# A change to a kernel

A Trainium2 kernel in raw Bass. Each change is traced through the code before it is run; then its result is given, and at the end why.

## The inputs

From the reference program:

~~~python
D_MODEL = 2048
BATCH = 1
SEQ = 256
DEPTH = 2
GRID_W = 64
CTX_LEN = 256
N_MIXERS = 2
MIXER_MLA = 0
MIXER_FOURIER = 1
N_MLA_LAYERS = (DEPTH + 1) // 2
N_FNO_LAYERS = DEPTH // 2
N_HEADS = 16
Q_LORA = 512
KV_LORA = 512
QK_NOPE = 128
QK_ROPE = 64
V_DIM = 128
ROPE_BASE = 10000.0
Q_BLOCK = 128
SM_SCALE = (QK_NOPE + QK_ROPE) ** -0.5
FNO_GROUPS = 8
FNO_GROUP_DIM = D_MODEL // FNO_GROUPS
D_FF = 5632
CONV_W = 3
NORM_EPS = 1e-6
N_MOD = 6
kernel_name = "hybrid_mla_fnet_convffn_dit"
_drawn_inputs = setup_inputs
def setup_inputs(seed: int = 0) -> dict:
    key = jax.random.key(seed)
    ks = jax.random.split(key, 20)
    nrm = jax.random.normal
    f32 = jnp.float32
    D = D_MODEL
    return {
        "x": nrm(ks[0], (BATCH, SEQ, D), f32),
        "c": nrm(ks[1], (BATCH, D), f32),
        "ctx": nrm(ks[2], (BATCH, CTX_LEN, D), f32),
        "c_ctx": nrm(ks[3], (D,), f32),
        "ada_w": nrm(ks[4], (DEPTH, D, N_MOD * D), f32) * D ** -0.5,
        "ada_b": nrm(ks[5], (DEPTH, N_MOD * D), f32) * 0.02,
        "norm1_g": 1.0 + 0.02 * nrm(ks[6], (DEPTH, D), f32),
        "norm2_g": 1.0 + 0.02 * nrm(ks[7], (DEPTH, D), f32),
        "mla_w_dqkv": nrm(ks[8], (N_MLA_LAYERS, D, Q_LORA + KV_LORA + QK_ROPE), f32) * D ** -0.5,
        "mla_q_norm_g": 1.0 + 0.02 * nrm(ks[9], (N_MLA_LAYERS, Q_LORA), f32),
        "mla_kv_norm_g": 1.0 + 0.02 * nrm(ks[10], (N_MLA_LAYERS, KV_LORA), f32),
        "mla_w_uq": nrm(ks[11], (N_MLA_LAYERS, Q_LORA, N_HEADS * (QK_NOPE + QK_ROPE)), f32) * Q_LORA ** -0.5,
        "mla_w_ukv": nrm(ks[12], (N_MLA_LAYERS, KV_LORA, N_HEADS * (QK_NOPE + V_DIM)), f32) * KV_LORA ** -0.5,
        "mla_w_o": nrm(ks[13], (N_MLA_LAYERS, N_HEADS * V_DIM, D), f32) * (N_HEADS * V_DIM) ** -0.5,
        "fno_w": nrm(ks[14], (N_FNO_LAYERS, D, D), f32) * D ** -0.5,
        "ffn_w_up": nrm(ks[15], (DEPTH, D, 2 * D_FF), f32) * D ** -0.5,
        "ffn_conv_w": nrm(ks[16], (DEPTH, CONV_W, 2 * D_FF), f32) * CONV_W ** -0.5,
        "ffn_conv_b": nrm(ks[17], (DEPTH, 2 * D_FF), f32) * 0.02,
        "ffn_w_down": nrm(ks[18], (DEPTH, D_FF, D), f32) * D_FF ** -0.5,
        "final_norm_g": 1.0 + 0.02 * nrm(ks[19], (D,), f32),
    }
def setup_inputs(seed=0):
    import zlib
    import numpy as np
    out = dict(_drawn_inputs(seed))
    spreads = {}
    factors = {'norm1_g': 6.941,
     'norm2_g': 2.841,
     'mla_q_norm_g': 8.0,
     'mla_kv_norm_g': 8.0,
     'ffn_conv_b': 3.589,
     'final_norm_g': 2.922}
    for name, (base, spread) in spreads.items():
        noise = np.random.default_rng([zlib.crc32(name.encode()), seed]).standard_normal(out[name].shape)
        drawn = base * np.exp(spread * noise) if base else spread * noise
        out[name] = __import__('jax').numpy.asarray(drawn.astype(out[name].dtype))
    for name, factor in factors.items():
        out[name] = (out[name] * factor).astype(out[name].dtype)
    return out
~~~

## The kernel

This version passes the check below. Parts that the changes do not touch are left out, as marked.

~~~python
from contextlib import ExitStack
import numpy as np
import concourse.bass as bass
from concourse import mybir
P = 128
D = 2048
KT = D // P
SEQ = 256
NTOK = 2 * SEQ
HEADS = 16
LORA = 512
LT = LORA // P
ROPE = 64
VD = 128
SM_SCALE = (128 + ROPE) ** -0.5
# ... lines 16 to 19 left out
UNIT = P
CH = 8 * UNIT
RING = 4
EARLY_RING = 2 * RING
GRID_W = 64
# ... lines 25 to 40 stand in the diff
C_HEAD = N_PRO
N_HEAD = 2 * HEADS
C_WO = C_HEAD + N_HEAD
C_FFN0 = C_WO + 2 * KT
N_FFN = FT * 4 + FT * KT // 8
C_FNO = C_FFN0 + N_FFN
C_FFN1 = C_FNO + 2 * KT
N_CHUNKS = C_FFN1 + N_FFN
SH1, SC1, G1, SH2, SC2, G2 = range(6)
ADA_BLOCKS = [(G1, 1), (SC2, 1), (SH2, 1), (G2, 2), (6 + SC1, 2), (6 + SH2, 1), (6 + SC2, 1), (6 + G2, 1)]
B_DQKV, B_HEADS, B_WO, B_UP0, B_DOWN0, B_PART0, B_FNO, B_UP1 = range(8)
ADA_AT = [0]
# ... lines 53 to 59 stand in the diff
    es = ExitStack()
    with es:
        base = -(-nc.sbuf_base // 64) * 64
        room = nc.sbuf_usable_end - base
        es.enter_context(nc.sbuf_tensor("arena", [P, (room - 64) // 4], f32))
        cursor = [0]
        def at(name, shape, dtype, offset):
            return nc.alloc_sbuf_tensor_at(name, shape, dtype, offset=base + offset)
        def place(name, shape, dtype=f32):
            offset = cursor[0]
            cursor[0] += -(-4 * int(np.prod(shape[1:])) // 32) * 32
            assert cursor[0] <= room - 64, (name, cursor[0], room)
            return at(name, shape, dtype, offset)
        x = place("x", [P, KT, SEQ])
        h_hi = place("h_hi", [P, KT, SEQ], f32r)
        h_at = cursor[0]
        h_lo = place("h_lo", [P, KT, SEQ], f32r)
        h_pre = at("h_pre", [P, KT, SEQ], f32, h_at)
        cursor[0] += 32
        early = at("early", [P, EARLY_RING, CH], f32, cursor[0])
        raw = place("raw", [P, RING, CH])
# ... lines 81 to 86 stand in the diff
        sq = place("sq", [P, NTOK])
        sqt_at = cursor[0]
        sqt = place("sqt", [P, 2, SEQ])
        cq_sq = at("cq_sq", [P, LT, SEQ], f32, rs_at + 4 * NTOK)
        conv_at = cursor[0]
        conv_s = place("conv_s", [P, 2 * FT, 4])
        const_s = place("const_s", [P, 2, P])
        mod = place("mod", [P, 12, KT])
        mod_c = place("mod_c", [P, 2, KT])
# ... lines 96 to 98 left out
        scl = place("scl", [P, 5, KT])
# ... lines 100 to 105 left out
        rinv = place("rinv", [P, 2])
        warm = place("warm", [P, 1])
        ident, ones = const_s[:, 0, :], const_s[:, 1, :]
        phase_at = cursor[0]
        ckv_hi = place("ckv_hi", [P, LT, NTOK], f32r)
# ... lines 111 to 122 stand in the diff
        kn_hi = place("kn_hi", [P, 2, NTOK], f32r)
        kn_lo = place("kn_lo", [P, 2, NTOK], f32r)
        v_hi = place("v_hi", [P, 2, 4, 2 * VD], f32r)
        v_lo = place("v_lo", [P, 2, 4, 2 * VD], f32r)
        qr_hi = place("qr_hi", [P, 2, SEQ], f32r)
        qr_lo = place("qr_lo", [P, 2, SEQ], f32r)
        pt_at = cursor[0]
# ... lines 130 to 135 left out
        hc_hi = at("hc_hi", [P, KT, SEQ], f32r, heads_at)
        ctx_sq = at("ctx_sq", [P, KT, SEQ], f32, heads_at)
        hc_lo = at("hc_lo", [P, KT, SEQ], f32r, heads_at + 4 * KT * SEQ)
        ctx_s = at("ctx_s", [P, KT, SEQ], f32, heads_at + 4 * KT * SEQ)
# ... lines 140 to 146 left out
        cursor[0] = phase_at
# ... lines 148 to 152 left out
        cursor[0] = phase_at
        ab_hi = place("ab_hi", [P, 2, 2, 2 * SEQ], f32r)
        cursor[0] = phase_at + 4 * PARTS[1] * SEQ
        dft_hi = place("dft_hi", [P, 2, 3 * SEQ], f32r)
        o = cursor[0]
        dft_lo = place("dft_lo", [P, 2, 3 * SEQ], f32r)
        dft_s = at("dft_s", [P, 2, 3 * SEQ], f32, o)
        assert cursor[0] <= phase_at + 4 * PARTS[0] * SEQ
        ab_lo = place("ab_lo", [P, 2, 2, 2 * SEQ], f32r)
        f_hi = place("f_hi", [P, KT, SEQ], f32r)
        f_lo = place("f_lo", [P, KT, SEQ], f32r)
        bank = [es.enter_context(nc.psum_tensor(f"bank{i}", [P, 512], f32)) for i in range(8)]
        sem = lambda name: es.enter_context(nc.semaphore(name))
# ... lines 166 to 173 stand in the diff
        rows_out, rows_turned = sem("rows_out"), sem("rows_turned")
        acc_cleared, ada_summed, mod_done, scl_done = (
# ... lines 176 to 182 stand in the diff
            sem("kr_taken"), sem("kr_rot"), sem("kr_step"), sem("kr_hi_done"), sem("kr_ready"), sem("kr_zero"))
        tile_done, tile_taken, y_done, y_free = sem("tile_done"), sem("tile_taken"), sem("y_done"), sem("y_free")
        proj_done, proj_taken, kq_hi, v_hi_done, rope_step, qr_hi_done, qr_ready = (
            sem(n) for n in ("proj_done", "proj_taken", "kq_hi", "v_hi_done", "rope_step", "qr_hi_done", "qr_ready"))
        s_done, mx_done, negmax_done, exp_done, rinv_done, diag_done = (
            sem(n) for n in ("s_done", "mx_done", "negmax_done", "exp_done", "rinv_done", "diag_done"))
        t_done, pt_hi_done, pt_ready, o_done, o_hi_done, o_taken = (
            sem(n) for n in ("t_done", "pt_hi_done", "pt_ready", "o_done", "o_hi_done", "o_taken"))
        mid_done, left_done, silu_done, gated, a_hi_done, a_ready = (
            sem(n) for n in ("mid_done", "left_done", "silu_done", "gated", "a_hi_done", "a_ready"))
        dft_hi_done, dft_ready, ab_done, ab_hi_done, ab_ready, f_hi_done = (
            sem(n) for n in ("dft_hi_done", "dft_ready", "ab_done", "ab_hi_done", "ab_ready", "f_hi_done"))
# ... lines 195 to 205 left out
        def row(t, i):
            return one(t[:, bass.ds(i, 1), :])
        def source(c):
            return early[:, c % EARLY_RING, :] if c < C_RAW else raw[:, c % RING, :]
        def early_bank(g, e):
# ... lines 211 to 219 stand in the diff
            return 3 + 2 * n
        def head_chunk(n):
            return C_HEAD + 3 + 2 * n
        B_K, B_Q, B_V, B_R = 0, 1, (2, 0), 2
        block = es.enter_context(nc.Block())
        @block.sync
        def _(sp):
            def load_chunk(c, slot):
                sp.dma_start(raw[:, slot, :], one(weights[bass.ds(c, 1), :, :].rearrange("o p n -> p o n")))\
                    .then_inc(raw_in[slot], 16)
            def load_early(c):
                sp.dma_start(early[:, c % EARLY_RING, :], weights[c, :, :]).then_inc(early_in[c % EARLY_RING], 16)
            def follow_split(c, slot):
                if isinstance(c, int) and c + RING >= N_CHUNKS:
                    return
                sp.wait_ge(lo_done, c + 1)
                load_chunk(c + RING, slot)
            def follow_ada(a, slot):
                if isinstance(a, int) and a + RING >= N_ADA:
                    return
                sp.wait_ge(ada_used, a + 1)
                sp.dma_start(ada[:, slot, :], one(ada_late[bass.ds(a + RING, 1), :, :].rearrange("o p n -> p o n")))\
# ... lines 242 to 254 stand in the diff
            sp.dma_start(bias_s[:, :, :], ada_b).then_inc(small_in, 16)
            sp.dma_start(rope_s[:, :], rope).then_inc(small_in, 16)
# ... lines 257 to 262 stand in the diff
            for s in range(RING):
                sp.wait_ge(lo_done, C_RAW - RING + s + 1)
                sp.dma_start(ada[:, s, :], ada_late[s, :, :]).then_inc(ada_in[s], 16)
            for c in range(C_RAW, C_HEAD + 7):
                follow_split(c, c % RING)
# ... lines 268 to 276 left out
            sp.wait_ge(t_done, 2 * HEADS)
            sp.dma_start(conv_s[:, :, :], conv[0]).then_inc(conv_in, 16)
# ... lines 279 to 285 left out
            def ffn(c0, layer):
# ... lines 287 to 314 left out
                if layer == 0:
                    sp.wait_ge(chunk_used, c2)
                    sp.dma_start(dft_s[:, :, :], dft).then_inc(dft_in, 16)
# ... lines 318 to 324 left out
            sp.wait_ge(tile_taken, T_DFT)
            sp.dma_start(conv_s[:, :, :], conv[1]).then_inc(conv_in, 16)
            square(C_FNO, B_FNO)
            ffn(C_FFN1, 1)
            for q in range(4):
                sp.wait_ge(pre_done, H_OUT + 4 * (q + 1))
                sp.dma_start(outT[:, 4 * q:4 * q + 4, :], h_pre[:, 4 * q:4 * q + 4, :]).then_inc(stored, 16)
            sp.wait_ge(stored, 64)
        @block.gpsimd
        def _(pool):
            def residual_squares(Y0, round_, after):
                pool.wait_ge(*after)
                t0, a0 = KT * round_, SQ_ADDS * round_
                def square_of(m, s):
                    pool.wait_ge(y_free, 2 + Y0 + m + 1)
                    xm = row(x, m)
                    pool.tensor_tensor(sqt[:, s, :], xm, xm, ALU.mult).then_inc(sqt_done, 1)
                def add(m, s):
                    pool.wait_ge(sqt_done, t0 + m + 1)
                    pool.wait_ge(sq_done, a0 + m)
                    pool.tensor_tensor(sq[:, 0:SEQ], sq[:, 0:SEQ], sqt[:, s, :], ALU.add).then_inc(sq_done, 1)
# ... lines 346 to 359 left out
        def _(act):
            def split(c, rounds):
                slot = rounds % RING
                act.wait_ge(raw_in[slot], 4 * (c - slot) + 16 - 4 * C_RAW)
                act.wait_ge(chunk_used, c - RING + 1)
                act.copy(w_hi[:, slot, :], raw[:, slot, :]).then_inc(hi_done, 1)
            act.wait_ge(cond_in, 16)
            act.activation(silu_c[:, :, :], cond_s[:, :, :], ACT.Silu).then_inc(silu_c_done, 1)
            act.wait_ge(silu_c_done, 1)
            act.copy(silu_s[:, :, 0:2], silu_c[:, :, :]).then_inc(silu_split, 1)
            def std(k, cols):
                act.wait_ge(var_done, k)
                act.activation(rstd[:, 0:cols], rstd[:, 0:cols], ACT.Sqrt).then_inc(std_done, 1)
            def split_early(c):
                if c < C_RAW:
                    act.wait_ge(early_in[c % EARLY_RING], 16 * (c // EARLY_RING + 1))
                else:
                    act.wait_ge(raw_in[c % RING], 4 * (c - C_RAW - c % RING) + 16)
                if c >= RING:
                    act.wait_ge(chunk_used, c - RING + 1)
# ... lines 380 to 386 stand in the diff
                act.wait_ge(chunk_used, C_OF["ada", g, KT - 1] + 1)
                for e in range(2):
# ... lines 389 to 421 stand in the diff
                    act.copy(kr_hi[0:ROPE, 0, :], kro[0:ROPE, :]).then_inc(kr_hi_done, 1)
                    act.copy(kr_hi[ROPE:P, 1, :], kro[ROPE:P, :]).then_inc(kr_hi_done, 1)
                if kind == "cq" and (g, k) == (2, 1):
                    std(2, NTOK)
            def cq_square(t):
                act.wait_ge(chunk_used, C_OF["cq", t, 1] + 1)
                act.activation(cq_sq[:, t, :], cq_bank(t), ACT.Square).then_inc(lat_sq, 1)
            cq_square(0)
            cq_square(1)
            for m in range(LT):
                act.wait_ge(lat_pre, m + 1)
                act.copy(ckv_hi[:, m, :], ckv[:, m, :]).then_inc(lat_hi, 1)
# ... lines 434 to 440 left out
            for m in range(LT):
                act.wait_ge(lat_pre, LT + m + 1)
                act.copy(cq_hi[:, m, :], cq[:, m, :]).then_inc(lat_hi, 1)
# ... lines 444 to 448 left out
            def kq_evac(buf, n_proj, c):
                act.wait_ge(proj_done, n_proj)
                act.copy(kn_hi[:, buf, :], bank[B_K][:, :]).then_inc(kq_hi, 1)
                act.wait_ge(chunk_used, c + 1)
                act.copy(qn_hi[:, buf, :], bank[B_Q][:, 0:SEQ]).then_inc(kq_hi, 1)
            def qr_evac(p, buf):
                act.wait_ge(rope_step, 3 * p + 3)
                act.copy(qr_hi[:, buf, :], tq[:, :]).then_inc(qr_hi_done, 1)
            def exps(n):
                for qt in range(2):
                    act.wait_ge(negmax_done, 2 * n + qt + 1)
                    act.activation(prob[:, qt, :], bank[4 + qt][:, :], ACT.Exp, bias=negmax[:, qt:qt + 1],
                                   scale=SM_SCALE, accum_out=psum_row[:, qt:qt + 1]).then_inc(exp_done, 1)
# ... lines 462 to 468 left out
            def step(n, s, p, last, top):
# ... lines 470 to 492 left out
                act.copy(row(h_hi, n), bank[3][:, 0:SEQ]).then_inc(o_hi_done, 1)
# ... lines 494 to 502 left out
            def normed(k, h0, shift, between=None):
                std(k, SEQ)
                for m in range(KT):
                    act.wait_ge(pre_done, h0 + m + 1)
                    act.activation(h_hi[:, m, :], h_pre[:, m, :], ACT.Identity, bias=mod[:, shift, m:m + 1])\
                        .then_inc(h_hi_done, 1)
                    if between:
                        between(m)
            def ffn(c0, T0, P0, layer):
                def pair(c, T, Pn, f, j, s):
                    split(c + 4, c0)
                    split(c + 5, c0 + 1)
                    for g in range(2):
                        act.wait_ge(chunk_used, c + 2 * g + 2)
                        taps = conv_s[:, bass.ds(2 * f + g, 1), :]
                        act.activation(cv[:, s, g, :], bank[(T0 + 2 * s + g) % 4][:, 0:SEQ], ACT.Identity,
                                       bias=taps[:, :, 3], scale=taps[:, :, 1]).then_inc(mid_done, 1)
# ... lines 520 to 547 left out
            def spectrum(g):
                for t in range(2):
                    act.wait_ge(ab_done, 2 * g + t + 1)
                    act.copy(ab_hi[:, g % 2, t, :], bank[4 + t][:, :]).then_inc(ab_hi_done, 1)
            def back(g):
                for m in (2 * g, 2 * g + 1):
                    act.wait_ge(tile_done, m + 1)
                    act.copy(f_hi[:, m, :], bank[(T_DFT + m) % 4][:, 0:SEQ]).then_inc(f_hi_done, 1)
# ... lines 556 to 571 left out
        def _(dve):
            def split(c, slot):
                dve.wait_ge(hi_done, c + 1)
                dve.tensor_tensor(w_lo[:, slot, :], raw[:, slot, :], w_hi[:, slot, :].bitcast(f32), ALU.subtract)\
                    .then_inc(lo_done, 1)
            def lo_of(dst, src, hi_part, done):
                dve.tensor_tensor(dst, src, hi_part.bitcast(f32), ALU.subtract).then_inc(done, 1)
# ... lines 579 to 585 left out
            def ada_step(b, k, e, a):
# ... lines 587 to 594 left out
                dve.scalar_tensor_tensor(part, ada[:, slot, :], one(silu_c[:, bass.ds(k, 1), 0:1]), part,
                                         ALU.mult, ALU.add).then_inc(ada_used, 1)
            def mods(b):
                first, n = ADA_BLOCKS[b]
                dve.wait_ge(ada_summed, b + 1)
                dve.tensor_tensor(mod[:, first:first + n, :], bank[7][:, 0:n * KT].rearrange("p (n k) -> p n k", n=n),
                                  bias_s[:, first:first + n, :], ALU.add).then_inc(mod_done, 1)
            def scales(i, scale, gain, need):
                dve.wait_ge(mod_done, need)
                dve.scalar_tensor_tensor(scl[:, i, :], scale, 1.0, gain_s[:, gain, :], ALU.add, ALU.mult)\
                    .then_inc(scl_done, 1)
            def invert(k, cols):
                dve.wait_ge(std_done, k)
                dve.reciprocal(rstd[:, 0:cols], rstd[:, 0:cols]).then_inc(rstd_done, 1)
                dve.wait_ge(rstd_done, k)
# ... lines 610 to 615 left out
            def split_early(c):
                dve.wait_ge(hi_done, c + 1)
                dve.tensor_tensor(w_lo[:, c % RING, :], source(c), w_hi[:, c % RING, :].bitcast(f32), ALU.subtract)\
                    .then_inc(lo_done, 1)
            def variance(cols, n):
                dve.tensor_scalar(rstd[:, 0:cols], bank[6][:, 0:cols], 1.0 / n, EPS, ALU.mult, ALU.add)\
                    .then_inc(var_done, 1)
            def first_mods(g):
                ks = slice(QK * g, QK * g + QK)
                dve.wait_ge(rows_turned, g + 1)
                first = bank[7][:, 0:2 * 2 * KT].rearrange("p (m k s) -> p m k s", m=2, s=2)
                dve.tensor_tensor(mod_c[:, :, ks], first[:, :, ks, 1], bias_s[:, 0:2, ks], ALU.add).then_inc(mod_done, 1)
                dve.tensor_tensor(mod[:, 0:2, ks], first[:, :, ks, 0], bias_s[:, 0:2, ks], ALU.add).then_inc(mod_done, 1)
                for i, md in ((1, mod_c), (0, mod)):
                    dve.wait_ge(mod_done, 2 * g + 2 - i)
# ... lines 631 to 647 stand in the diff
            def kr_turn():
                dve.wait_ge(kr_rot, 1)
                dve.tensor_tensor(krt[:, :], bank[7][:, 0:SEQ], sin, ALU.mult).then_inc(kr_step, 1)
                dve.tensor_tensor(kro[:, SEQ:NTOK], kro[:, SEQ:NTOK], cos, ALU.mult).then_inc(kr_step, 1)
                dve.wait_ge(kr_step, 2)
                dve.tensor_tensor(kro[:, SEQ:NTOK], kro[:, SEQ:NTOK], krt[:, :], ALU.add).then_inc(kr_step, 1)
# ... lines 654 to 657 left out
            def kr_low():
                dve.wait_ge(kr_hi_done, 1)
                lo_of(kr_lo[0:ROPE, 0, :], kro[0:ROPE, :], kr_hi[0:ROPE, 0, :], kr_ready)
                dve.wait_ge(kr_hi_done, 2)
                lo_of(kr_lo[ROPE:P, 1, :], kro[ROPE:P, :], kr_hi[ROPE:P, 1, :], kr_ready)
            def kv_normalise():
                invert(2, NTOK)
                for m in range(LT):
                    dve.scalar_tensor_tensor(ckv[:, m, :], bank[m][:, :], lgain_s[:, 1, m:m + 1], rstd[:, :],
# ... lines 667 to 699 stand in the diff
                    if (g, k) == (1, 0):
                        kr_turn()
                    if (g, k) == (1, 1):
                        kr_low()
                    if (g, k) == (2, 0):
                        dve.wait_ge(norm_summed, NRM_KV + 1)
                        variance(NTOK, LORA)
# ... lines 707 to 713 left out
            dve.wait_ge(norm_summed, NRM_Q + 1)
# ... lines 715 to 717 left out
            for m in range(LT):
                dve.scalar_tensor_tensor(cq[:, m, :], cq_bank(m), lgain_s[:, 0, m:m + 1], rstd[:, 0:SEQ],
                                         ALU.mult, ALU.mult).then_inc(lat_pre, 1)
            for m in range(LT):
                dve.wait_ge(lat_hi, LT + m + 1)
# ... lines 723 to 733 left out
            def rope_take(c):
                dve.wait_ge(chunk_used, c + 1)
                dve.tensor_copy(qraw[:, :], bank[B_R][:, 0:SEQ]).then_inc(proj_taken, 1)
            def rope_turn(p, q, n_proj):
                dve.wait_ge(proj_taken, q + 1)
                dve.tensor_tensor(tq[:, :], qraw[:, :], cos, ALU.mult).then_inc(rope_step, 1)
                dve.wait_ge(proj_done, n_proj)
                dve.wait_ge(rope_step, 3 * p + 1)
                dve.tensor_tensor(qraw[:, :], bank[B_R][:, 0:SEQ], sin, ALU.mult).then_inc(proj_taken, 1)
                dve.wait_ge(proj_taken, q + 4)
                dve.tensor_tensor(tq[:, :], tq[:, :], qraw[:, :], ALU.add).then_inc(rope_step, 2)
# ... lines 745 to 764 left out
            def step(n, s, p, last, top):
# ... lines 766 to 781 left out
                for qt in range(2):
                    dve.tensor_scalar(diag[:, qt, :], ident, rinv[:, qt:qt + 1], None, ALU.mult).then_inc(diag_done, 1)
# ... lines 784 to 952 left out
            def scale_l1f():
                mods(B_FNO)
                scales(4, mod[:, 6 + SC2, :], 3, MODS_EARLY + 7)
                dve.wait_ge(scl_done, MODS_EARLY + 3)
# ... lines 957 to 960 left out
            for m in range(KT):
                dve.scalar_tensor_tensor(h_pre[:, m, :], x[:, m, :], gain_s[:, 4, m:m + 1], rstd[:, 0:SEQ],
                                         ALU.mult, ALU.mult).then_inc(pre_done, 1)
        @block.tensor
        def _(pe):
            def product(out, slot, u, hi_part, lo_part, first, last):
                wh = w_hi[:, slot, u * UNIT:(u + 1) * UNIT]
                wl = w_lo[:, slot, u * UNIT:(u + 1) * UNIT]
# ... lines 969 to 975 left out
            def residual_sum(round_):
# ... lines 977 to 979 left out
                pe.matmul(bank[6][:, 0:SEQ], ones, sqt[:, 1, :], start=False, stop=True)\
                    .then_inc(norm_summed, 1)
            def lat_sum(squares, cols, need):
                pe.wait_ge(lat_sq, need)
                for t in range(LT):
                    mm = pe.matmul(bank[6][:, 0:cols], ones, squares[:, t, :], start=(t == 0), stop=(t == LT - 1))
                mm.then_inc(norm_summed, 1)
# ... lines 987 to 994 left out
            def turn(g):
                if g == 0:
                    pe.wait_ge(small_in, 16 * 4)
# ... lines 998 to 1003 left out
            def first_sums(n, r):
                src = (ctx_sq, h_pre)[n]
                pe.wait_ge(sq0_done, 4 * n + r + 1)
                for k in range(QK * r, QK * r + QK):
                    mm = pe.matmul(bank[6][:, n * SEQ:(n + 1) * SEQ], ones, src[:, k, :],
                                   start=(k == 0), stop=(k == KT - 1))
                if r == 3:
                    mm.then_inc(norm_summed, 1)
            def early_rows_of(c, g, k):
                pe.wait_ge(lo_done, c + 1)
# ... lines 1014 to 1019 left out
                        mm = pe.matmul(bank[early_bank(g, e)][0:4, :], silu_s[:, k, :],
                                       w[:, c % RING, e * 512:(e + 1) * 512],
                                       start=(k == 0 and w is w_hi), stop=(k == KT - 1 and w is w_lo))
                mm.then_inc(chunk_used, 1)
# ... lines 1024 to 1037 stand in the diff
                    k = 8 * half + u
                    if k == 4:
                        turn(QUARTERS - 1)
                    if k >= KT - QK:
                        pe.wait_ge(h_ready, 2 * (k + 1))
                    mm = both_streams(bank[6][:, :], c % RING, u, k)
                mm.then_inc(chunk_used, 1)
            def latent_q(c, t, half):
                pe.wait_ge(lo_done, c + 1)
                for u in range(8):
                    k = 8 * half + u
                    mm = product(cq_bank(t), c % RING, u, h_hi[:, k, :], h_lo[:, k, :], k == 0, k == KT - 1)
# ... lines 1050 to 1069 stand in the diff
                    latent_q(c, g, k)
                    if (g, k) == (0, 1):
                        lat_sum(acc0[:, :].rearrange("p (t n) -> p t n", t=LT), NTOK, LT)
            def values(buf, slot, c, q, halves=(0, 1)):
                pe.wait_ge(lo_done, c + 1)
                for e in halves:
# ... lines 1076 to 1083 left out
                    mm.then_inc(chunk_used if e else proj_done, 1)
            def keys(slot, c, k_free):
                pe.wait_ge(lo_done, c + 1)
# ... lines 1087 to 1090 left out
            def queries(slot, q_free):
# ... lines 1092 to 1095 left out
                mm.then_inc(chunk_used, 1)
            def rope_queries(slot, c, q):
                pe.wait_ge(lo_done, c + 1)
# ... lines 1099 to 1101 left out
                mm.then_inc(chunk_used, 1)
# ... lines 1103 to 1119 left out
            pe.wait_ge(lat_ready, LT)
# ... lines 1121 to 1124 left out
            pe.wait_ge(lat_ready, 2 * LT)
# ... lines 1126 to 1179 left out
            def up(c0, T0, i, h0=None):
# ... lines 1181 to 1190 left out
                for g in range(0 if h0 is None else 2, 4):
                    pe.wait_ge(tile_taken, T0 + 4 * i + g - 3)
                    for k in range(KT):
# ... lines 1194 to 1198 left out
                        if k % 8 == 7:
                            mm.then_inc(chunk_used, 1)
            def ffn(c0, T0, P0, Y0, h0, layer):
# ... lines 1202 to 1207 left out
                with pe.Fori(0, KT // 2) as i:
                    for t in range(2):
                        pe.wait_ge(y_free, Y0 + 2 * i + t + 1)
                        for k in range(PARTS[0]):
                            e = 4 * t + k // 8
                            if k % 8 == 0:
                                pe.wait_ge(lo_done, c1 + 8 * i + e + 1)
# ... lines 1215 to 1217 left out
                            if k % 8 == 7:
                                mm.then_inc(chunk_used, 1)
# ... lines 1220 to 1225 left out
                for t in range(KT):
                    pe.wait_ge(y_free, Y0 + KT + t + 1)
                    for k in range(PARTS[1]):
                        u = PARTS[1] * t + k
                        c = c3 + u // 8
                        if u % 8 == 0:
                            pe.wait_ge(lo_done, c + 1)
# ... lines 1233 to 1236 left out
                        if u % 8 == 7:
                            mm.then_inc(chunk_used, 1)
# ... lines 1239 to 1247 left out
            def spectrum(g):
                for t in range(2):
                    if g:
                        pe.wait_ge(ab_ready, 2 * g - 1 + t)
                    for k in range(2):
                        tok = slice(t * P, (t + 1) * P)
                        m = 2 * g + k
                        pe.wait_ge(h_ready, H_L1 + m + 1)
# ... lines 1256 to 1281 left out
def tile_blocks(w):
    k, m = w.shape
    return w.reshape(k // P, P, m // P, P).transpose(2, 0, 1, 3)
def as_chunks(blocks):
    return blocks.reshape(-1, 8, P, P).transpose(0, 2, 1, 3).reshape(-1, P, CH)
def weight_stream(early, w_dqkv, w_uq, w_ukv, w_o, fno_w, w_up, w_down):
    out = np.empty((N_CHUNKS, P, CH), np.float32)
    at = [0]
# ... lines 1290 to 1302 stand in the diff
            put(as_chunks(w_cq[g, 8 * k:8 * k + 8]))
    q = w_uq.reshape(LORA, HEADS, P + ROPE)
    kv = w_ukv.reshape(LORA, HEADS, P + VD)
    def kq(h):
        return as_chunks(np.concatenate([tile_blocks(kv[:, h, :P])[0], tile_blocks(q[:, h, :P])[0]]))
    def values(p):
        w = kv[:, 2 * p:2 * p + 2, P:].reshape(LT, P, 2 * VD)
        return w.transpose(1, 0, 2).reshape(1, P, CH)
# ... lines 1311 to 1337 left out
def constants():
    ident_ones = np.stack([np.eye(P), np.ones((P, P))], 1).astype(np.float32)
    half = ROPE // 2
# ... lines 1341 to 1353 left out
    rope = np.concatenate([np.cos(ang), np.sin(ang), turn, pairing], 1).astype(np.float32)
# ... lines 1355 to 1358 left out
def kernel(**inputs):
# ... lines 1360 to 1363 left out
    g = {k: _np.asarray(v) for k, v in inputs.items()}
    def columns(v):
        return _np.moveaxis(v.reshape(v.shape[:-1] + (-1, P)), -1, 0)
    ident_ones, rope, dft = constants()
    aw = g["ada_w"].reshape(2, D, 6, D)
    rows = aw.reshape(2, KT, P, 6, 2, CH).transpose(0, 3, 1, 4, 2, 5).reshape(12, KT, 2, P, CH)
    early = aw[0, :, 0:2].reshape(KT, P, 2, QUARTERS, QK * P).transpose(3, 0, 1, 2, 4).reshape(QUARTERS, KT, P, CH)
    late = _np.empty((N_ADA, P, CH), _np.float32)
    for b, (first, n) in enumerate(ADA_BLOCKS):
# ... lines 1373 to 1378 stand in the diff
        "cond": columns(_np.stack([g["c"][0], g["c_ctx"]])).transpose(0, 2, 1),
        "ada_late": late,
        "ada_b": columns(g["ada_b"].reshape(12, D)),
        "gains": columns(_np.concatenate([g["norm1_g"], g["norm2_g"], g["final_norm_g"][None]])),
# ... lines 1383 to 1388 stand in the diff
        "dft": dft,
    }
    nc = _bacc.Bacc("TRN2", target_bir_lowering=False, num_devices=1)
    args = []
    for name, a in arrays.items():
        arrays[name] = a = _np.ascontiguousarray(a)
        args.append(nc.dram_tensor(name, a.shape, _mybir.dt.from_np(a.dtype), kind="ExternalInput").ap())
    out = nc.dram_tensor("outT", (P, KT, SEQ), _mybir.dt.float32, kind="ExternalOutput").ap()
    backbone(nc, *args, out)
# ... lines 1398 to 1400 left out
~~~

## The check

Each version is built for the chip and then run in the instruction-level simulator with its race detector on. The run must end, and the outputs must be finite and agree with the reference within bounds. A version can fail by a data race, a semaphore race, a deadlock, NaN or inf, wrong values, a read of memory that it has not written, or a refusal by the build. The simulator fills memory that was never written with NaN and refuses most reads of bytes that still belong to an earlier tile.

## Change 1, to the kernel above

~~~diff
--- before.py
+++ after.py
@@ -25,16 +25,9 @@
 QUARTERS = 4
 QK = KT // QUARTERS
 MODS_EARLY = 2 * QUARTERS
-def prologue():
-    plan = []
-    for g in range(QUARTERS):
-        for k in range(KT):
-            plan.append(("ada", g, k))
-            if g and k in (11, 13):
-                plan.append(("ckv", g - 1, (k - 11) // 2))
-    plan += [("kr", 0, 0), ("kr", 0, 1), ("ckv", QUARTERS - 1, 0), ("ckv", QUARTERS - 1, 1)]
-    return plan + [("cq", t, e) for t in range(LT) for e in range(2)]
-PLAN = prologue()
+N_ADA0 = QUARTERS * KT
+PLAN = [("ada", g, k) for g in range(QUARTERS) for k in range(KT)]
+PLAN += [("kr", 0, 0), ("kr", 0, 1)] + [("cq", t, e) for t in range(LT) for e in range(2)]
 C_OF = {step: c for c, step in enumerate(PLAN)}
 N_PRO = len(PLAN)
 C_RAW = N_PRO - 2
@@ -53,7 +46,7 @@
 for _first, _n in ADA_BLOCKS:
     ADA_AT.append(ADA_AT[-1] + 32 * _n)
 N_ADA = ADA_AT[-1]
-def backbone(nc, xT, ctxT, cond, ada_late, ada_b, gains, lat_gains, weights, conv, consts, rope,
+def backbone(nc, xT, ctxT, cond, ada_late, ada_b, gains, lat_gains, weights, kv_weights, conv, consts, rope,
              dft, outT):
     f32, f32r = mybir.dt.float32, mybir.dt.float32r
     ALU, ACT, AX = mybir.AluOpType, mybir.ActivationFunctionType, mybir.AxisListType
@@ -81,6 +74,7 @@
         ada = place("ada", [P, RING, CH])
         w_hi = place("w_hi", [P, RING, CH], f32r)
         w_lo = place("w_lo", [P, RING, CH], f32r)
+        acc0_at = cursor[0]
         acc0 = place("acc0", [P, D])
         rs_at = cursor[0]
         rstd = place("rstd", [P, NTOK])
@@ -111,12 +105,17 @@
         o = cursor[0]
         ckv_lo = place("ckv_lo", [P, LT, NTOK], f32r)
         ckv = at("ckv", [P, LT, NTOK], f32, o)
+        cq_at = cursor[0]
         cq_hi = place("cq_hi", [P, LT, SEQ], f32r)
         o = cursor[0]
         cq_lo = place("cq_lo", [P, LT, SEQ], f32r)
         cq = at("cq", [P, LT, SEQ], f32, o)
+        kr_at = cursor[0]
         kr_hi = place("kr_hi", [P, 2, NTOK], f32r)
         kr_lo = place("kr_lo", [P, 2, NTOK], f32r)
+        kv_raw = at("kv_raw", [P, 2, CH], f32, kr_at)
+        kv_hi = [at(f"kv_hi{e}", [P, CH], f32r, o) for e, o in enumerate((acc0_at, cq_at))]
+        kv_lo = [at(f"kv_lo{e}", [P, CH], f32r, o + 4 * CH) for e, o in enumerate((acc0_at, cq_at))]
         heads_at = cursor[0]
         qn_hi = place("qn_hi", [P, 2, SEQ], f32r)
         qn_lo = place("qn_lo", [P, 2, SEQ], f32r)
@@ -166,8 +165,9 @@
         raw_in = [sem(f"raw_in{s}") for s in range(RING)]
         ada_in = [sem(f"ada_in{s}") for s in range(RING)]
         early_in = [sem(f"early_in{s}") for s in range(EARLY_RING)]
-        cond_in, x_in, ctx_in, const_in, small_in, conv_in, dft_in = (
-            sem(n) for n in ("cond_in", "x_in", "ctx_in", "const_in", "small_in", "conv_in", "dft_in"))
+        x_in, ctx_in = [[sem(f"{n}_in{r}") for r in range(4)] for n in ("x", "ctx")]
+        cond_in, const_in, small_in, conv_in, dft_in = (
+            sem(n) for n in ("cond_in", "const_in", "small_in", "conv_in", "dft_in"))
         stored = sem("stored")
         hi_done, lo_done, chunk_used = sem("hi_done"), sem("lo_done"), sem("chunk_used")
         silu_c_done, silu_split, ada_used = sem("silu_c_done"), sem("silu_split"), sem("ada_used")
@@ -176,7 +176,9 @@
             sem("acc_cleared"), sem("ada_summed"), sem("mod_done"), sem("scl_done"))
         sq_done, sqt_done, norm_summed, var_done, std_done, rstd_done = (
             sem(n) for n in ("sq_done", "sqt_done", "norm_summed", "var_done", "std_done", "rstd_done"))
-        sq0_done, lat_sq = sem("sq0_done"), sem("lat_sq")
+        sq0_done, lat_sq, lat_done, xr_done = sem("sq0_done"), sem("lat_sq"), sem("lat_done"), sem("xr_done")
+        kv_in = [sem(f"kv_in{e}") for e in range(2)]
+        kv_hi_done, kv_lo_done, kv_used = sem("kv_hi_done"), sem("kv_lo_done"), sem("kv_used")
         pre_done, h_hi_done, h_ready = sem("pre_done"), sem("h_hi_done"), sem("h_ready")
         lat_pre, lat_hi, lat_ready = sem("lat_pre"), sem("lat_hi"), sem("lat_ready")
         kr_taken, kr_rot, kr_step, kr_hi_done, kr_ready, kr_zero = (
@@ -211,9 +213,8 @@
             return 4 + (2 * g + e) % 3
         def cq_bank(t):
             return (bank[4][:, 0:SEQ], bank[4][:, SEQ:NTOK], bank[5][:, 0:SEQ], bank[7][:, 0:SEQ])[t]
-        PRE_AT = {4: (0, 1), 5: (2, 3), 6: (4,), 7: (5,), 8: (6,), 9: (7,)}
-        HI_AT = {5: (0, 1), 6: (2, 3), 7: (4,), 8: (5,), 9: (6,), 10: (7,)}
-        LO_AT = {5: (0,), 6: (1, 2), 7: (3,), 8: (4,), 9: (5,), 10: (6,), 11: (7,)}
+        def tile_of(g, j):
+            return QK * g + j // 2, j % 2 == 0
         def proj_index(n):
             return 6 + 4 * n
         def proj_at(n):
@@ -242,13 +243,18 @@
                     .then_inc(ada_in[slot], 16)
             sp.dma_start(cond_s[:, :, :], cond).then_inc(cond_in, 16)
             sp.dma_start(const_s[:, :, :], consts).then_inc(const_in, 16)
-            for c in range(2):
-                load_early(c)
-            sp.dma_start(ctx_s[:, :, :], ctxT).then_inc(ctx_in, 16)
-            for c in range(2, 4):
-                load_early(c)
-            sp.dma_start(x[:, :, :], xT).then_inc(x_in, 16)
-            for c in range(4, EARLY_RING):
+            for r in range(4):
+                ks = slice(QK * r, QK * r + QK)
+                sp.dma_start(ctx_s[:, ks, :], ctxT[:, ks, :]).then_inc(ctx_in[r], 16)
+            for r in range(4):
+                ks = slice(QK * r, QK * r + QK)
+                sp.dma_start(x[:, ks, :], xT[:, ks, :]).then_inc(x_in[r], 16)
+            def load_kv(g):
+                for e in range(2):
+                    if g:
+                        sp.wait_ge(kv_lo_done, 2 * g - 1 + e)
+                    sp.dma_start(kv_raw[:, e, :], kv_weights[2 * g + e, :, :]).then_inc(kv_in[e], 16)
+            for c in range(EARLY_RING):
                 load_early(c)
             sp.dma_start(gain_s[:, :, :], gains).then_inc(small_in, 16)
             sp.dma_start(lgain_s[:, :, :], lat_gains).then_inc(small_in, 16)
@@ -257,6 +263,8 @@
             for c in range(EARLY_RING, C_RAW):
                 sp.wait_ge(lo_done, c - EARLY_RING + 1)
                 load_early(c)
+                if c % KT == 2 and c < N_ADA0 + KT:
+                    load_kv(c // KT - 1)
             for c in range(C_RAW, C_RAW + RING):
                 sp.wait_ge(lo_done, c - EARLY_RING + 1)
                 load_chunk(c, c % RING)
@@ -380,7 +388,7 @@
                 act.copy(w_hi[:, c % RING, :], source(c)).then_inc(hi_done, 1)
             def piece_squares(n, r):
                 src, dst, loaded = ((ctx_s, ctx_sq, ctx_in), (x, h_pre, x_in))[n]
-                act.wait_ge(loaded, 16)
+                act.wait_ge(loaded[r], 16)
                 act.activation(dst[:, QK * r:QK * r + QK, :], src[:, QK * r:QK * r + QK, :], ACT.Square)\
                     .then_inc(sq0_done, 1)
             def rows(g):
@@ -389,33 +397,46 @@
                     act.copy(early_rows[0:4, g, e * 512:(e + 1) * 512], bank[early_bank(g, e)][0:4, :])\
                         .then_inc(rows_out, 1)
             def first_hi(g, j):
-                k, context = QK * g + j // 2, j % 2 == 0
-                act.wait_ge(pre_done, 2 * QK * g + j + 1)
-                dst, src, md = (hc_hi, ctx_s, mod_c) if context else (h_hi, h_pre, mod)
-                act.activation(dst[:, k, :], src[:, k, :], ACT.Identity, bias=md[:, SH1, k:k + 1])\
-                    .then_inc(h_hi_done, 1)
+                k, context = tile_of(g, j)
+                dst, src, i, md = (hc_hi, ctx_s, 1, mod_c) if context else (h_hi, h_pre, 0, mod)
+                act.activation(dst[:, k, :], src[:, k, :], ACT.Identity, bias=md[:, SH1, k:k + 1],
+                               scale=scl[:, i, k:k + 1]).then_inc(h_hi_done, 1)
+                act.activation(src[:, k, :], src[:, k, :], ACT.Identity, bias=md[:, SH1, k:k + 1],
+                               scale=scl[:, i, k:k + 1]).then_inc(pre_done, 1)
+            def kv_high(g, e):
+                act.wait_ge(kv_in[e], 16 * (g + 1))
+                if g:
+                    act.wait_ge(kv_used, g)
+                act.copy(kv_hi[e][:, :], kv_raw[:, e, :]).then_inc(kv_hi_done, 1)
+            def first_ready(g):
+                act.wait_ge(scl_done, 2 * g + 2)
+                act.wait_ge(xr_done, 2 * QK * (g + 1))
+            for n in range(2):
+                for r in range(4):
+                    piece_squares(n, r)
             for c, (kind, g, k) in enumerate(PLAN):
                 split_early(c)
-                if kind == "ada" and g == 0:
-                    if 3 <= k < 11:
-                        piece_squares((k - 3) // 4, (k - 3) % 4)
-                    if k == 14:
-                        std(1, NTOK)
+                if c == 5:
+                    std(1, NTOK)
                 if kind == "ada" and g:
                     if k == 1:
                         rows(g - 1)
-                    for j in HI_AT.get(k, ()):
-                        first_hi(g - 1, j)
+                    if k in (4, 5):
+                        kv_high(g - 1, k - 4)
+                    if k == 5:
+                        first_ready(g - 1)
+                    if 5 <= k < 13:
+                        first_hi(g - 1, k - 5)
                 if kind == "kr" and k == 1:
                     rows(QUARTERS - 1)
-                    for j in range(4):
-                        first_hi(QUARTERS - 1, j)
-                if kind == "ckv" and g == QUARTERS - 1 and k == 0:
-                    for j in range(4, 2 * QK):
+                    kv_high(QUARTERS - 1, 0)
+                    kv_high(QUARTERS - 1, 1)
+                    first_ready(QUARTERS - 1)
+                    for j in range(2 * QK):
                         first_hi(QUARTERS - 1, j)
                 if kind == "cq" and (g, k) in ((0, 1), (1, 0)):
-                    act.wait_ge(chunk_used, C_OF["ckv", QUARTERS - 1, g] + 1)
                     for t in (2 * g, 2 * g + 1):
+                        act.wait_ge(lat_done, max(t + 1, 2))
                         act.activation(acc0[:, t * NTOK:(t + 1) * NTOK], bank[t][:, :], ACT.Square).then_inc(lat_sq, 1)
                 if kind == "cq" and (g, k) == (1, 1):
                     act.wait_ge(kr_step, 3)
@@ -631,17 +652,18 @@
                     dve.scalar_tensor_tensor(scl[:, i, ks], md[:, SC1, ks], 1.0, gain_s[:, 0, ks], ALU.add, ALU.mult)\
                         .then_inc(scl_done, 1)
                 dve.wait_ge(scl_done, 2 * g + 2)
-            def first_pre(g, j):
-                k, context = QK * g + j // 2, j % 2 == 0
-                dst, src, i, cols = (ctx_s, ctx_s, 1, slice(0, SEQ)) if context else (h_pre, x, 0, slice(SEQ, NTOK))
-                dve.scalar_tensor_tensor(dst[:, k, :], src[:, k, :], scl[:, i, k:k + 1], rstd[:, cols],
-                                         ALU.mult, ALU.mult).then_inc(pre_done, 1)
+            def normalised(g, j):
+                k, context = tile_of(g, j)
+                dst, src, cols = (ctx_s, ctx_s, slice(0, SEQ)) if context else (h_pre, x, slice(SEQ, NTOK))
+                dve.tensor_tensor(dst[:, k, :], src[:, k, :], rstd[:, cols], ALU.mult).then_inc(xr_done, 1)
             def first_lo(g, j):
-                k, context = QK * g + j // 2, j % 2 == 0
-                dst, src, hi_part, md = (hc_lo, ctx_s, hc_hi, mod_c) if context else (h_lo, h_pre, h_hi, mod)
-                dve.wait_ge(h_hi_done, 2 * QK * g + j + 1)
-                dve.scalar_tensor_tensor(dst[:, k, :], src[:, k, :], md[:, SH1, k:k + 1], hi_part[:, k, :].bitcast(f32),
-                                         ALU.add, ALU.subtract).then_inc(h_ready, 1)
+                k, context = tile_of(g, j)
+                dst, src, hi_part = (hc_lo, ctx_s, hc_hi) if context else (h_lo, h_pre, h_hi)
+                dve.wait_ge(pre_done, 2 * QK * g + j + 1)
+                lo_of(dst[:, k, :], src[:, k, :], hi_part[:, k, :], h_ready)
+            def kv_low(g, e):
+                dve.wait_ge(kv_hi_done, 2 * g + e + 1)
+                lo_of(kv_lo[e][:, :], kv_raw[:, e, :], kv_hi[e][:, :], kv_lo_done)
             def kr_take():
                 dve.wait_ge(chunk_used, C_OF["kr", 0, 1] + 1)
                 dve.tensor_copy(kro[:, :], bank[6][:, :]).then_inc(kr_taken, 1)
@@ -667,33 +689,33 @@
                                              ALU.mult, ALU.mult).then_inc(lat_pre, 1)
             for c, (kind, g, k) in enumerate(PLAN):
                 split_early(c)
-                if kind == "ada" and g == 0:
-                    if k == 13:
-                        dve.wait_ge(norm_summed, 2)
-                        variance(NTOK, D)
-                    if k == 15:
-                        invert(1, NTOK)
+                if c == 4:
+                    dve.wait_ge(norm_summed, 2)
+                    variance(NTOK, D)
+                if c == 6:
+                    invert(1, NTOK)
+                if kind == "ada" and g == 0 and k >= 8:
+                    normalised((k - 8) // 4, 2 * (k % 4))
+                    normalised((k - 8) // 4, 2 * (k % 4) + 1)
+                if kind == "ada" and g in (1, 2) and k >= 12:
+                    normalised(g + 1, 2 * (k - 12))
+                    normalised(g + 1, 2 * (k - 12) + 1)
                 if kind == "ada" and g:
                     if k == 3:
                         if g == 1:
                             dve.wait_ge(const_in, 16)
                             dve.wait_ge(small_in, 16 * 4)
                         first_mods(g - 1)
-                    for j in PRE_AT.get(k, ()):
-                        first_pre(g - 1, j)
-                    for j in LO_AT.get(k, ()):
-                        first_lo(g - 1, j)
+                    if k in (5, 6):
+                        kv_low(g - 1, k - 5)
+                    if 6 <= k < 14:
+                        first_lo(g - 1, k - 6)
                 if kind == "kr" and k == 1:
                     first_mods(QUARTERS - 1)
-                    for j in range(6):
-                        first_pre(QUARTERS - 1, j)
-                        if j >= 2:
-                            first_lo(QUARTERS - 1, j - 2)
-                if kind == "ckv" and g == QUARTERS - 1 and k == 0:
-                    for j in range(6, 2 * QK + 2):
-                        if j < 2 * QK:
-                            first_pre(QUARTERS - 1, j)
-                        first_lo(QUARTERS - 1, j - 2)
+                    kv_low(QUARTERS - 1, 0)
+                    kv_low(QUARTERS - 1, 1)
+                    for j in range(2 * QK):
+                        first_lo(QUARTERS - 1, j)
                 if kind == "cq":
                     if (g, k) == (0, 1):
                         kr_take()
@@ -1024,14 +1046,31 @@
             def both_streams(out, slot, u, k):
                 product(out[:, 0:SEQ], slot, u, hc_hi[:, k, :], hc_lo[:, k, :], k == 0, False)
                 return product(out[:, SEQ:NTOK], slot, u, h_hi[:, k, :], h_lo[:, k, :], False, k == KT - 1)
-            def latent_kv(c, g, half):
-                pe.wait_ge(lo_done, c + 1)
-                for u in range(8):
-                    t, k = 2 * half + u // QK, QK * g + u % QK
-                    if half == 0 and u < QK:
-                        pe.wait_ge(h_ready, 2 * (k + 1))
-                    mm = both_streams(bank[t][:, :], c % RING, u, k)
-                mm.then_inc(chunk_used, 1)
+            def latent_kv(g, t, kk):
+                k, u = QK * g + kk, (t % 2) * QK + kk
+                wh, wl = [w[t // 2][:, u * UNIT:(u + 1) * UNIT] for w in (kv_hi, kv_lo)]
+                for n, (hh, hl) in enumerate(((hc_hi, hc_lo), (h_hi, h_lo))):
+                    out = bank[t][:, n * SEQ:(n + 1) * SEQ]
+                    pe.matmul(out, wh, hh[:, k, :], start=(k == 0 and n == 0), stop=False)
+                    pe.matmul(out, wh, hl[:, k, :], start=False, stop=False)
+                    mm = pe.matmul(out, wl, hh[:, k, :], start=False, stop=(k == KT - 1 and n == 1))
+                return mm
+            def latent_kv_pair(g, i):
+                if i == 0:
+                    pe.wait_ge(kv_lo_done, 2 * g + 2)
+                if i % 2 == 0:
+                    pe.wait_ge(h_ready, 2 * (QK * g + i // 2 + 1))
+                for t in (2 * (i % 2), 2 * (i % 2) + 1):
+                    mm = latent_kv(g, t, i // 2)
+                if i == 7:
+                    mm.then_inc(kv_used, 1)
+            def latent_kv_last():
+                pe.wait_ge(kv_lo_done, 2 * QUARTERS)
+                pe.wait_ge(h_ready, 2 * KT)
+                for t in range(LT):
+                    for kk in range(QK):
+                        mm = latent_kv(QUARTERS - 1, t, kk)
+                    mm.then_inc(lat_done, 1)
             def rope_keys(c, half):
                 pe.wait_ge(lo_done, c + 1)
                 for u in range(8):
@@ -1050,20 +1089,23 @@
                 mm.then_inc(chunk_used, 1)
             pe.wait_ge(const_in, 16)
             pe.wait_ge(silu_split, 2)
+            for i in range(7):
+                first_sums(i // 4, i % 4)
             for c, (kind, g, k) in enumerate(PLAN):
                 if kind == "ada":
                     early_rows_of(c, g, k)
-                    if g == 0 and 4 <= k < 12:
-                        first_sums((k - 4) // 4, (k - 4) % 4)
+                    if c == 0:
+                        first_sums(1, 3)
                     if g and k == 1:
                         turn(g - 1)
-                elif kind == "ckv":
-                    latent_kv(c, g, k)
-                    if g == QUARTERS - 1 and k == 1:
+                    if g and k >= 8:
+                        latent_kv_pair(g - 1, k - 8)
+                elif kind == "kr":
+                    rope_keys(c, k)
+                    if k == 1:
+                        latent_kv_last()
                         pe.wait_ge(kr_taken, 1)
                         pe.matmul(bank[7][:, 0:SEQ], rot, kro[:, SEQ:NTOK], start=True, stop=True).then_inc(kr_rot, 1)
-                elif kind == "kr":
-                    rope_keys(c, k)
                 else:
                     if (g, k) == (LT - 1, 0):
                         pe.wait_ge(kr_step, 1)
@@ -1290,13 +1332,11 @@
     def put(chunks):
         out[at[0]:at[0] + len(chunks)] = chunks
         at[0] += len(chunks)
-    w_cq, w_ckv = tile_blocks(w_dqkv[:, :LORA]), tile_blocks(w_dqkv[:, LORA:2 * LORA])
+    w_cq = tile_blocks(w_dqkv[:, :LORA])
     w_kr = np.concatenate([w_dqkv[:, 2 * LORA:]] * 2, 1)
     for kind, g, k in PLAN:
         if kind == "ada":
             put(early[g, k][None])
-        elif kind == "ckv":
-            put(as_chunks(w_ckv[2 * k:2 * k + 2, QK * g:QK * g + QK]))
         elif kind == "kr":
             put(as_chunks(tile_blocks(w_kr)[0, 8 * k:8 * k + 8]))
         else:
@@ -1373,6 +1413,9 @@
         late[ADA_AT[b]:ADA_AT[b + 1]] = rows[first:first + n].transpose(1, 0, 2, 3, 4).reshape(-1, P, CH)
     conv = _np.concatenate([g["ffn_conv_w"], g["ffn_conv_b"][:, None]], 1)
     conv = conv.reshape(2, 4, 2, FT, P).transpose(0, 4, 3, 2, 1).reshape(2, P, 2 * FT, 4)
+    w_ckv = tile_blocks(g["mla_w_dqkv"][0][:, LORA:2 * LORA])
+    kv_weights = _np.concatenate([as_chunks(w_ckv[2 * e:2 * e + 2, QK * q:QK * q + QK])
+                                  for q in range(QUARTERS) for e in range(2)])
     arrays = {
         "xT": columns(g["x"][0]).transpose(0, 2, 1),
         "ctxT": columns(g["ctx"][0]).transpose(0, 2, 1),
@@ -1383,6 +1426,7 @@
         "lat_gains": columns(_np.concatenate([g["mla_q_norm_g"], g["mla_kv_norm_g"]])),
         "weights": weight_stream(early, g["mla_w_dqkv"][0], g["mla_w_uq"][0], g["mla_w_ukv"][0], g["mla_w_o"][0],
                                  g["fno_w"][0], g["ffn_w_up"], g["ffn_w_down"]),
+        "kv_weights": kv_weights,
         "conv": conv,
         "consts": ident_ones,
         "rope": rope,
~~~

### Trace

1. Hunks in order.
   - PLAN loses its 8 ckv entries.
   - `kv_weights` becomes an argument.
   - `acc0_at`, `cq_at`, `kr_at` are named; `kv_raw`, `kv_hi`, `kv_lo` are laid over acc0, cq and kr.
   - `x_in`, `ctx_in` become four semaphores each; `lat_done`, `xr_done`, `kv_in`, `kv_hi_done`, `kv_lo_done`, `kv_used` are new.
   - `tile_of` replaces the three tables.
   - sync: quartered x/ctx loads and `load_kv`.
   - ACT: squares first, scale folded into `first_hi`, `kv_high`.
   - DVE: `normalised`, `first_lo` by `lo_of`, `kv_low`.
   - PE: sums first, `latent_kv_pair`, `latent_kv_last`.
   - Host: the ckv weights leave the stream and form a new array.

2. Constants. PLAN is 64 + 2 + 8 = 74 and C_RAW = 72. `raw_in` arithmetic needs C_RAW % 4 = 0, and 72 gives it. Chunk 72 goes to raw slot 0, over early slot 0, last held by chunk 64; `sp.wait_ge(lo_done, c - EARLY_RING + 1)` is 65. `ada` slot s lies over early slot 4+s, chunk 68+s, and the wait is 69+s. C_HEAD = 74 is 2 mod 4, as 82 was. Closed.

3. Bytes. CH floats are 4096 B. acc0 is 8192 B, so kv_hi[0] and kv_lo[0] fill it exactly. cq_hi and cq_lo are 4096 B each, adjacent: kv_hi[1], kv_lo[1]. kr_hi and kr_lo are 4096 B each: kv_raw, ending at `heads_at`. No overlap with ctx_s or hc_*.

4. Start. ACT runs eight `piece_squares`, each waiting on `loaded[r]` at 16; they need nothing from PE. PE runs `first_sums` for i = 0..6, does c = 0, then (1, 3). The sums write bank 6; chunk 0 writes banks 4 and 5. Bank 6 is next written at c = 16 (g = 1, e = 0), which waits `lo_done` 17, later in DVE order than `variance`. DVE at c = 4 waits `norm_summed` 2, and PE reaches that needing only `lo_done` 1. ACT at c = 5 takes `std`, and DVE at c = 6 inverts. No cycle.

5. `normalised`: c = 8..11 does group 0, c = 12..15 group 1, g=1 k=12..15 group 2, g=2 k=12..15 group 3. The count is 8 per group. Are squares still being read from `h_pre` when DVE writes it? `norm_summed` 2 sits on the last sum, and the Trainium skill's TensorE page says matmuls complete in program order. The same chain covers the x and ctx loads. `invert` ends on a wait for `rstd_done`, so rstd is ready.

6. ACT `first_ready(g)` waits `scl_done` 2g+2 and `xr_done` 8(g+1). At g = 1, k = 5: 2 and 8. DVE produced the scl values at k = 3, after PE's `turn(0)` at k = 1, which depends on ACT's rows at k = 1. The eighth xr came at c = 11. For g = 3: 6 and 24, both earlier. `md` precedes `scl`. Each tile is read to form hi, then rewritten in place and counted by `pre_done`. Could DVE see pre_done without hi? ScalarE's queue is strict FIFO, and both increments come from ACT in order; the hi write precedes the in-place write that reads the same tile. The fp32 value stored is the value rounded into hi, so `src - hi` is the right low part. The per-partition `scale` is one that ACTIVATE accepts.

7. `pre_done` now comes from ACT 32 times and from DVE afterwards. Can the two mix? DVE waits for 32 in its last `first_lo`, before any increment of its own. Totals for `pre_done`, `h_hi_done` and `h_ready` stay at 32. Closed.

8. kv stream. `c % KT == 2` at 18, 34, 50, 66 loads groups 0..3. For g = 1 the waits are `kv_lo_done` 1 and 2, which are exactly the reads of kv_raw[0] and [1]; ACT's reads precede these through `kv_hi_done`. For g = 3 they are 5 and 6, made at c = 53 and 54. `kv_high(g, e)` waits 16(g+1) on its own slot's semaphore and `kv_used` g, so PE has finished group g-1. `kv_low` inherits this. Last group: ACT at c = 65 waits `kv_in` 64; sync needs only `lo_done` 59 and `kv_lo_done` 6 to send it. Closed.

9. Schedule at g = 2: DVE's `first_lo(1, j)` runs at k = 6 + j. PE's pair i at k = 8 + i waits h_ready 8 + 2(i//2 + 1). i = 0 needs 10, given at DVE k = 7; i = 2 needs 12, given at k = 9; i = 6 needs 16, given at k = 13. PE at chunk k already waits for that chunk's split, and ACT's chunk_used wait is three behind. No ring closes.

10. Pair indices: i = 0 gives t = 0, 1 with kk = 0; i = 7 gives t = 2, 3 with kk = 3. u = (t%2)*4 + kk matches `w_ckv[2*e:2*e+2, QK*q:...]` flattened as (t%2, k). Only the k = 0, n = 0 matmul starts each bank; n = 1 then meets clear bits and overwrites, which is the PSUM page's first idiom with disjoint columns. Banks 0-3 are not used by `early_bank`, whose values are 4, 5, 6.

11. Tail. PE at c = 64 calls `turn(3)`, whose rows come from ACT at c = 65; ACT's split there needs chunk_used 62. DVE at c = 65 does `first_mods(3)` before `kv_low`, while ACT does `kv_high` before waiting for `scl_done` 8: each side's first act does not need the other's second. rope_keys for k < 12 is covered by the earlier h_ready wait of 24; k >= 12 waits for itself. Then `latent_kv_last` raises lat_done to 4 before `kr_taken` is awaited. DVE takes kr at c = 67; ACT's split of 67 needs chunk_used 64, and 66 is already reached. No deadlock.

12. Overlays at the tail. ACT squares t = 0, 1 into acc0 bytes 0-4095, which is kv_hi[0]. PE reads kv_*[0] for t = 0 and 1 only; `act.wait_ge(lat_done, max(t + 1, 2))` waits for both. t = 2, 3 land in kv_lo[0], also free by then. PE writes bank 3 while ACT reads bank 2, so banks differ. cq is written after `norm_summed` NRM_Q+1, later on PE than the kv products. kr_hi is written after `kr_step` 3, which DVE reaches after `kv_low(3, 1)`.

13. kr_hi and kr_lo have unused halves behind `kr_zero`. If they were cleared at the start, kv_raw would overwrite the zeros. The clearing lines are left out, and so is the acc0 clearing behind `acc_cleared`; nothing printed shows a conflict, and acc0 already held squares at the tail.

14. Lat sum: PE after `latent_q` (0, 1) waits `lat_sq` 4. ACT reaches the last two at c = 68 with chunk_used 65, available. Bank 6 was read by kr_take before `kr_taken`.

15. Weighing. Printed waits close every new dependency between engines. The riskiest access is the acc0 square over kv_hi[0], closed by `max(t + 1, 2)`. The remaining doubt is where the kr halves are zeroed. A pass is forecast.

Verdict before the run: it passes the check (chance of passing: 80 in 100).

### Result

The version passed the check. It also gave the right result on a Trainium2 chip.

## Why change 1 passed

A near version failed with a semaphore race:

~~~text
SemaphoreRace: Activation (I-1922) waits for semaphore $118 ctx_in >= 16, which can be met by SP (I-131) (incremented it to 16) and also by SP (I-134) (incremented it to 64): on hardware the wait may pass after either.
~~~

From that version to this one:

~~~diff
--- before.py
+++ after.py
@@ -166,6 +166,7 @@
         ada_in = [sem(f"ada_in{s}") for s in range(RING)]
         early_in = [sem(f"early_in{s}") for s in range(EARLY_RING)]
-        cond_in, x_in, ctx_in, const_in, small_in, conv_in, dft_in = (
-            sem(n) for n in ("cond_in", "x_in", "ctx_in", "const_in", "small_in", "conv_in", "dft_in"))
+        x_in, ctx_in = [[sem(f"{n}_in{r}") for r in range(4)] for n in ("x", "ctx")]
+        cond_in, const_in, small_in, conv_in, dft_in = (
+            sem(n) for n in ("cond_in", "const_in", "small_in", "conv_in", "dft_in"))
         stored = sem("stored")
         hi_done, lo_done, chunk_used = sem("hi_done"), sem("lo_done"), sem("chunk_used")
@@ -245,8 +246,8 @@
             for r in range(4):
                 ks = slice(QK * r, QK * r + QK)
-                sp.dma_start(ctx_s[:, ks, :], ctxT[:, ks, :]).then_inc(ctx_in, 16)
+                sp.dma_start(ctx_s[:, ks, :], ctxT[:, ks, :]).then_inc(ctx_in[r], 16)
             for r in range(4):
                 ks = slice(QK * r, QK * r + QK)
-                sp.dma_start(x[:, ks, :], xT[:, ks, :]).then_inc(x_in, 16)
+                sp.dma_start(x[:, ks, :], xT[:, ks, :]).then_inc(x_in[r], 16)
             def load_kv(g):
                 for e in range(2):
@@ -388,5 +389,5 @@
             def piece_squares(n, r):
                 src, dst, loaded = ((ctx_s, ctx_sq, ctx_in), (x, h_pre, x_in))[n]
-                act.wait_ge(loaded, 16 * (r + 1))
+                act.wait_ge(loaded[r], 16)
                 act.activation(dst[:, QK * r:QK * r + QK, :], src[:, QK * r:QK * r + QK, :], ACT.Square)\
                     .then_inc(sq0_done, 1)
~~~

The place that could break most easily is the split of the context and x loads into four DMAs each. SP issues four context quarters in a row with no wait between them, and ACT squares a quarter as soon as it is loaded. In the near version all four raised one `ctx_in`, and ACT waited `act.wait_ge(loaded, 16 * (r + 1))`. The message names the first such wait: `ctx_in >= 16` can be met by SP (I-131) or by SP (I-134), which brought the count to 64. A count of 16 therefore did not say which quarter had landed.

The message gives the rule. The Trainium skill's DMA page gives the mechanism: up to 16 engines each post part of the count and finish independently, so two DMAs in flight on one semaphore can fill each other's count. It asks for one semaphore per in-flight slot.

Here `.then_inc(ctx_in[r], 16)` and `.then_inc(x_in[r], 16)` give each quarter its own semaphore, and `act.wait_ge(loaded[r], 16)` can be met only by that quarter. The kv loads follow the same form: `kv_in[e]` has one load in flight, because SP waits `kv_lo_done` before it refills. The new overlays hold as well: `act.wait_ge(lat_done, max(t + 1, 2))` keeps the squares out of `kv_hi[0]` until banks 0 and 1 are finished.

The trace in hindsight. Steps 8 and 12 carry the forecast with correct counts for the kv slots and the acc0 overlay. The gap is the load semaphores: step 1 lists "four semaphores each" and step 4 says only that the squares wait on `loaded[r]` at 16. Neither asks whether other increments could meet that wait, which is the fault of the near version. Step 8 notes "its own slot's semaphore" for `kv_in`, the same idea, but does not apply it to x and ctx. Step 13 rested on left-out lines for clearing the kr halves and acc0. The result settles that doubt for this version, in the simulator and, by its own run, in the chip's output.

To carry over. When one DMA is cut into several that are in flight together, check that each piece raises its own semaphore, or that the wait asks for the full total; a partial count on a shared semaphore names no piece.
